# A change to a kernel

A Trainium2 kernel in raw Bass for eight cores. Each change is traced through the code before it is run; then its result is given, and at the end why.

## The inputs

From the reference program:

~~~python
D_MODEL = 1024
BATCH = 1
SEQ = 128
DEPTH = 2
DEC_BATCH = 1
DEC_SEQ = 512
PAST_LEN = 256
GRID_W = 64
HEAD_DIM = 64
RET_HEADS = 4
RWKV_HEADS = 8
MLSTM_HEADS = 4
RET_W = RET_HEADS * HEAD_DIM
RWKV_W = RWKV_HEADS * HEAD_DIM
MLSTM_W = MLSTM_HEADS * HEAD_DIM
MIX_W = RET_W + RWKV_W + MLSTM_W
RWKV_DECAY_RANK = 64
RWKV_A_RANK = 64
RWKV_GATE_RANK = 128
MLSTM_GATES = 2 * 2 * MLSTM_HEADS
RET_IN = 4 * RET_W
RWKV_IN = 3 * RWKV_W + RWKV_DECAY_RANK + RWKV_A_RANK + RWKV_GATE_RANK
MLSTM_IN = 4 * MLSTM_W + MLSTM_GATES
IN_COLS = RET_IN + RWKV_IN + MLSTM_IN
CHUNK = 128
ROPE_BASE = 10000.0
PEER_HEADS = 8
PEER_NKEYS = 128
PEER_EXPERTS = PEER_NKEYS * PEER_NKEYS
PEER_QDIM = 256
PEER_HALF = PEER_QDIM // 2
PEER_TOPK = 16
PEER_BLOCK = 128
DEEPNORM_ALPHA = (2 * DEPTH) ** 0.25
DEEPNORM_BETA = (8 * DEPTH) ** -0.25
LN_EPS = 1e-5
kernel_name = 'hybrid_ret_rwkv7_mlstm_peer_dit_step'
~~~

The reference program's inputs, by name, type and shape, before any split over the cores:

~~~text
x_prompt: float32 [1, 128, 1024]
x_sample: float32 [1, 512, 1024]
c: float32 [1, 1024]
state_ret: float32 [1, 2, 2, 4, 64, 64]
state_rwkv: float32 [1, 2, 2, 8, 64, 64]
state_mlstm_c: float32 [1, 2, 2, 4, 64, 64]
state_mlstm_n: float32 [1, 2, 2, 4, 64]
state_mlstm_m: float32 [1, 2, 2, 4]
c_ctx: float32 [1024]
w_mod: float32 [2, 1024, 6144]
b_mod: float32 [2, 6144]
w_in: float32 [2, 1024, 3856]
w_out: float32 [2, 1024, 1024]
ret_decay: float32 [2, 2, 4]
ret_gn: float32 [2, 2, 256]
rwkv_mu: float32 [2, 1792]
rwkv_w0: float32 [2, 2, 512]
rwkv_w_up: float32 [2, 2, 64, 512]
rwkv_a0: float32 [2, 2, 512]
rwkv_a_up: float32 [2, 2, 64, 512]
rwkv_g_up: float32 [2, 128, 512]
rwkv_kk: float32 [2, 512]
rwkv_ka: float32 [2, 512]
rwkv_rk: float32 [2, 512]
rwkv_gn: float32 [2, 2, 512]
mlstm_conv: float32 [2, 3, 512]
mlstm_gate_bias: float32 [2, 2, 2, 4]
mlstm_gn: float32 [2, 2, 256]
ln1: float32 [2, 2, 1024]
ln2: float32 [2, 2, 1024]
peer_wq: float32 [2, 1024, 2048]
peer_keys: float32 [2, 8, 2, 128, 128]
peer_u: float32 [2, 16384, 1024]
peer_v: float32 [2, 16384, 1024]
~~~

## The kernel

This version passes the check below. Parts that the changes do not touch are left out, as marked.

~~~python
from contextlib import ExitStack
import concourse.bass as bass
from concourse import mybir
P = 128
D_MODEL = 1024
KC = D_MODEL // P
NT = 4
TOK = NT * P
CORES = 8
LAT_CORES = 6
PRE_CORES = CORES - LAT_CORES
OWN_TILES = NT // 2
HALF_CORES = LAT_CORES // 2
HALF = OWN_TILES * P
LAT_ROWS = -(-HALF // HALF_CORES)
PRE_ROWS = P // PRE_CORES
OWN = 88
DEPTH = 2
# ... lines 19 to 23 left out
EXPERTS = P * P
# ... lines 25 to 31 left out
DENSE = NT - 1
TD = DENSE * P
NBATCH = TD // NB
GRP = 4
NGRP = P // GRP
NPRM = 46
AHEAD = GRP - 1
HID = GRP - 1
EXP_AFTER = (9, 17, 26)
# ... lines 41 to 50 stand in the diff
U32 = mybir.dt.uint32
F32R = mybir.dt.float32r
ALU = mybir.AluOpType
ACT = mybir.ActivationFunctionType
AX = mybir.AxisListType.X
ds = bass.ds
def tile(nc, ctx, name, shape, dt=F32):
    return ctx.enter_context(nc.sbuf_tensor(f"{name}_{nc.next_id()}", shape, dt))
class Chain:
    def __init__(self, eng, sem, before=0):
        self.eng, self.sem, self.before, self.n = eng, sem, before, 0
    def inc(self, ins):
        self.n += 1
        ins.then_inc(self.sem, 1)
    def sync(self):
        self.eng.wait_ge(self.sem, self.before + self.n)
    def __call__(self, ins):
        self.inc(ins)
        self.sync()
class Phase:
# ... lines 71 to 79 left out
    def sb(self, name, shape, dt=F32):
        return tile(self.nc, self.ctx, name, shape, dt)
# ... lines 82 to 96 left out
            def _(sp):
                for to, given in loads:
                    sp.dma_start(to, given).then_inc(ph.sem("loaded"), 16)
                sp.wait_ge(ph.sem("loaded"), 16 * len(loads))
        ph.meet()
def build(nc, D):
    with ExitStack() as ctx:
        def sb(name, shape, dt=F32):
            return tile(nc, ctx, name, shape, dt)
        PS = ctx.enter_context(nc.psum_tensor("PS", [P, 8, 512], F32))
        ident = sb("ident", [P, P])
# ... lines 108 to 116 left out
        row_loaded = [ctx.enter_context(nc.semaphore(f"row{b}_loaded")) for b in range(BUFS_DENSE + BUFS_OWN)]
# ... lines 118 to 120 left out
        for layer in range(DEPTH):
            last = layer == DEPTH - 1
            src = X if layer else D["x"]
            with ExitStack() as mixer:
                def mb(name, shape, dt=F32):
                    return tile(nc, mixer, name, shape, dt)
                B = {"chan": mb("chan", [P, CT, COLS]),
# ... lines 128 to 130 left out
                    hh, hl = tile(nc, part, "h_hi", [P, KC, TOK], F32R), tile(nc, part, "h_lo", [P, KC, TOK], F32R)
# ... lines 132 to 137 left out
                B["Y"] = mb("Y", [P, NT, D_MODEL])
# ... lines 139 to 146 left out
            with ExitStack() as ex:
                def eb(name, shape, dt=F32):
                    return tile(nc, ex, name, shape, dt)
                if last:
                    hrow = eb("hrow", [P, D_MODEL])
                    picks = eb("picks", [P, 3, P])
                    with nc.sbuf_tensor("h3T", [P, KC, P], F32) as h3T:
                        normalise(nc, XOWN, h3T, modT, 16, PS, ident, 1)
# ... lines 155 to 161 stand in the diff
                    picks = eb("picks", [P, 3, P])
                    hh, hl = eb("hh", [P, KC, TOK], F32R), eb("hl", [P, KC, TOK], F32R)
                    with nc.sbuf_tensor("h2T", [P, KC, TOK], F32) as h2T:
                        normalise(nc, X, h2T, modT, 16, PS, ident, NT, hh, hl)
                        token_rows(nc, h2T, DENSE, hrow, PS, ident)
                    with nc.sbuf_tensor("slots", [P, 3, TD], F32) as slots:
                        route(nc, D, layer, hh, hl, PS, ident, NT, picks, slots)
                    ffn = eb("ffn", [P, NT, D_MODEL])
                    experts(nc, D, layer, hh, hl, ffn, hrow, picks, row_loaded[:BUFS_DENSE], PS)
                    finish(nc, D, layer, ffn, X, X, grow, PS, ones, NT, (modT, scond, ident))
MOD_W = 2 * D_MODEL
# ... lines 173 to 181 left out
        mm = pe.matmul(PS[0:1, bank + c, :], scond[:, n % KC, :], wm[:, n % 3, c * 512:(c + 1) * 512], start=(n % KC == 0), stop=False)
# ... lines 183 to 200 left out
        mm = pe.transpose(PS[:, 4, j:j + 1], M["mrow"][:, j * P:(j + 1) * P], ident[0:1, 0:1])
# ... lines 202 to 206 left out
def keep_columns(dve, S, cols, modT, first):
# ... lines 208 to 210 left out
    scale = modT[:, first + 8:first + 16]
    dve.tensor_scalar(scale, scale, 1.0, None, ALU.add).then_inc(S("mod_ready"), 1)
    dve.wait_ge(S("mod_ready"), 2)
def normalise(nc, X, hT, modT, first, PS, ident, nt, hi=None, lo=None, columns=None):
    with Phase(nc, "x_loaded stats_ready var_ready root_ready inv_ready norm_ready turned cols_act cols_dve hi_ready lo_ready " + ("cond_loaded silu_ready " + MOD_COLUMNS if columns else "")) as ph:
        S = ph.sem
# ... lines 217 to 226 left out
        def turned(t, k):
# ... lines 228 to 231 left out
        with nc.Block() as block:
            @block.sync
            def _(sp):
                if columns:
                    sp.dma_start(cond[:], D["cond"]).then_inc(S("cond_loaded"), 16)
                    load_columns(sp, S, D, 0, M)
                else:
                    load_rows(sp)
            @block.vector
            def _(dve):
# ... lines 242 to 253 left out
                def norm(t):
                    if t >= 2:
                        dve.wait_ge(S("turned"), t - 1)
                    dve.tensor_scalar(xn[:, t % 2, :], x[:, t, :], mv[:, t, 0:1], rs[:, 1, t:t + 1], ALU.subtract, ALU.mult).then_inc(S("norm_ready"), 1)
# ... lines 258 to 280 left out
            def _(act):
# ... lines 282 to 287 left out
                for t in range(nt):
                    act.wait_ge(S("turned"), t + 1)
                    for k in range(HALF_K):
                        act.activation(hT[:, k, cols(t)], turned(t, k), ACT.Identity,
                                       scale=modT[:, first + 8 + k:first + 9 + k], bias=modT[:, first + k:first + k + 1]).then_inc(S("cols_act"), 1)
# ... lines 293 to 298 left out
            def _(pe):
                if columns:
                    pe.wait_ge(S("silu_ready"), 1)
                    make_columns(pe, S, PS, scond, ident, ones, M)
                    pe.wait_ge(S("mod_ready"), 2)
                for t in range(nt):
                    pe.wait_ge(S("norm_ready"), t + 1)
                    for k in range(KC):
                        mm = pe.transpose(turned(t, k), xn[:, t % 2, k * P:(k + 1) * P], ident[:])
                    mm.then_inc(S("turned"), 1)
        ph.meet()
def project_in(nc, D, layer, hh, hl, B, edge, PS):
    chan, tokm, prm = B["chan"], B["tokm"], B["prm"]
    NCH, TW = len(TOKEN_PARTS), max(w for _, w, _ in TOKEN_PARTS)
    own = layer == DEPTH - 1
# ... lines 314 to 322 left out
    with Phase(nc, "prm_loaded pads_zero wa_loaded wb_loaded ta_loaded tb_loaded hi_ready split acc_ready acc_read tacc_ready tacc_read edge_cut") as ph:
        S = ph.sem
# ... lines 325 to 330 left out
        with nc.Block() as block:
# ... lines 332 to 398 left out
            def _(dve):
# ... lines 400 to 409 left out
                second = chan[:, :, P + 1:P + 2]
# ... lines 411 to 414 left out
def prepare(nc, D, layer, B, modT, scond, grow, PS, ident, ones):
    chan, tokm, prm, kkn, gates = B["chan"], B["tokm"], B["prm"], B["kkn"], B["gates"]
    with Phase(nc, "c_loaded shifted conv_ready silu_done low_done key_ready square_ready sums_ready root_ready z_ready ln_ready "
                   "bias_loaded w0_loaded w1_loaded w2_loaded w_used rows_ready rows_kept cols_ready mod_ready dve_step act_step") as ph:
        S = ph.sem
# ... lines 420 to 435 left out
        with nc.Block() as block:
            @block.sync
            def _(sp):
                for to, given in loads:
                    sp.dma_start(to, given).then_inc(S("c_loaded"), 16)
                sp.dma_start(bmod[:], D["b_mod"][layer][0:1, MOD_W:3 * MOD_W]).then_inc(S("bias_loaded"), 16)
                load_mod(sp, S, D, layer, wm, (1, 2))
# ... lines 443 to 486 left out
            def _(act):
# ... lines 488 to 496 left out
                for part in range(2):
                    act.wait_ge(S("rows_ready"), part + 1)
                    rows = PS[0:1, 4 * part:4 * part + 4, :].rearrange("p b n -> p (b n)")
# ... lines 500 to 527 left out
def rwkv(nc, D, layer, B, keep, PS, ident, ones):
    with ExitStack() as ctx:
        W = {n: tile(nc, ctx, "r_" + n, s) for n, s in {
            "tri": [P, 2, 257],
            "strict": [P, 2, P], "near": [P, 2, P],
            "incl": [P, 2, P], "strictT": [P, 2, P],
            "lvl": [P, 4, P],
            "lora": [P, 2, 512],
# ... lines 536 to 546 left out
        with Phase(nc, "loaded zeroed") as ph:
            with nc.Block() as block:
                @block.sync
                def _(sp):
                    for to, given in loads:
                        sp.dma_start(to, given).then_inc(ph.sem("loaded"), 16)
                    sp.wait_ge(ph.sem("loaded"), 16 * len(loads))
                @block.gpsimd
                def _(pool):
                    zeroed = [B["Y"], B["rwkv_hist"], B["la_hist"], B["m_hist"]]
                    for part in zeroed:
                        pool.memset(part[:], 0.0).then_inc(ph.sem("zeroed"), 1)
                    pool.wait_ge(ph.sem("zeroed"), len(zeroed))
# ... lines 560 to 568 left out
def rwkv_tiles(nc, B, W, PS, ident, ones, keep, slots):
# ... lines 570 to 576 left out
    with Phase(nc, "dve_step " + " ".join(f"{n}{d}" for n in names.split() for d in range(2))) as ph:
        def S(name, d):
            return ph.sem(f"{name}{d}")
# ... lines 580 to 585 left out
        with nc.Block() as block:
            @block.scalar
            def _(act):
                def minus_rhs(half, d):
                    act.wait_ge(S("rh_ready", d), half + 1)
                    act.activation(W["L"][d][:, 0:2, :].rearrange("p j (x n) -> p x j n", x=2), parity(d, 0, HD), ACT.Copy,
                                   scale=-1.0).then_inc(S("rhn_ready", d), 1)
# ... lines 593 to 650 left out
            def _(dve):
                ch = Chain(dve, ph.sem("dve_step"))
                def start_state(d, js):
                    kept = keep[:, ds(steps[d], 1), way[d]]
# ... lines 655 to 679 left out
                for half in range(2):
                    for d in range(2):
                        E, G = W["E"][d], W["G"][d]
# ... lines 683 to 688 left out
                    for d in range(2):
                        L, E, ET = W["L"][d], W["E"][d], W["ET"][d]
# ... lines 691 to 736 left out
            def _(pool):
                for half in range(2):
                    for k, out in enumerate(("E", "ET", "E")):
                        for d in range(2):
                            last = (S("pow_ready", d), 3 * half + 3), (S("zp_ready", d), 3 * half + 3), (S("merge_ready", d), 6 * half + 1)
                            pool.wait_ge(*last[k])
                            pool.tensor_tensor(W[out][d][:], W["L"][d][:], bc(W["lvl"][:, k + 1, :], 1, 4), ALU.mult).then_inc(S("lm_ready", d), 1)
            @block.tensor
            def _(pe):
# ... lines 746 to 760 left out
                def step_out(half, d):
                    KR, G, s0, vt, L = (W[n][d] for n in ("KR", "G", "s0", "vt", "L"))
# ... lines 763 to 804 left out
                for half in range(2):
# ... lines 806 to 822 left out
                    for k in range(4):
                        for d in range(2):
                            E, ET, Z = (W[n][d] for n in ("E", "ET", "Z"))
# ... lines 826 to 877 left out
        def sb(name, shape, dt=F32):
            return tile(nc, ctx, name, shape, dt)
        W = {n: sb("l_" + n, s) for n, s in {
            "cum": [P, 2, P], "negm": [P, 2, P], "dist": [P, 2, P], "pos": [P, 2, 3],
            "rdec": [P, 8], "wret": [P, 2, 4, P], "fret": [P, 2, 3, 4],
            "state": [P, 2, 4, HD + 1],
            "m": [P, 2, 4]}.items()}
# ... lines 885 to 898 left out
                def _(pool):
                    for d in range(2):
                        pool.memset(W["va"][d][:], 1.0).then_inc(S("zeroed"), 1)
                    pool.wait_ge(S("zeroed"), 2)
                @block.sync
                def _(sp):
                    for to, given in loads:
                        sp.dma_start(to, given).then_inc(S("loaded"), 16)
                    sp.wait_ge(S("loaded"), 16 * len(loads))
                @block.scalar
                def _(act):
                    act.wait_ge(S("loaded"), 16 * len(loads))
                    act.activation(W["rdec"][:], W["rdec"][:], ACT.Exp).then_inc(S("lg_ready"), 1)
                    act.wait_ge(S("dist_ready"), 1)
                    act.activation(W["wret"][:], W["wret"][:], ACT.Exp).then_inc(S("w_ready"), 1)
                    act.activation(W["fret"][:], W["fret"][:], ACT.Exp).then_inc(S("w_ready"), 1)
                    act.wait_ge(S("w_ready"), 2)
# ... lines 916 to 950 left out
        S = ph.sem
        with nc.Block() as block:
            @block.gpsimd
            def _(pool):
                for d in dirs:
                    for i, c0 in enumerate((512, ML_V)):
                        pool.tensor_copy(W["va"][d][:, 4 * i:4 * i + 4, 0:HD], tokm[:, ds(tiles[d], 1), c0:c0 + 256].rearrange("p a (h n) -> p (a h) n", h=4)).then_inc(S("v_ready"), 1)
# ... lines 958 to 996 left out
                    dve.tensor_tensor(diag[:], bc(ident[:], 1, 4), bc(c[:], 2, P), ALU.mult).then_inc(S("diag_ready"), 1)
# ... lines 998 to 1096 left out
def mix_out(nc, D, layer, B, src, dst, grow, PS, ident, ones, sel=None, own_idx=None, own_loaded=None):
# ... lines 1098 to 1100 left out
    own = sel is not None
    nt = OWN_TILES if own else NT
    outs, ys = (1, nt) if own else (nt, 2)
    with Phase(nc, SEMS) as ph:
        S = ph.sem
        W = {n: ph.sb("m_" + n, s) for n, s in {
            "wo": [P, KC, D_MODEL], "gup": [P, 512], "gn": [P, 2, D_MODEL], "ln": [P, 2, D_MODEL], "hsel": [P, 2],
            "gb": [P, D_MODEL], "x": [P, D_MODEL], "y": [P, ys, D_MODEL], "sq": [P, D_MODEL], "T": [P, KC, P],
            "rk": [P, 4, P], "sil": [P, 256], "og": [P, 256], "bon": [P, 8],
            "mean": [P, 16], "var": [P, 2, 16], "st": [P, 2, 6], "mv": [P, 2, 4]}.items()}
# ... lines 1111 to 1113 left out
        with nc.Block() as block:
# ... lines 1115 to 1158 left out
            def _(act):
# ... lines 1160 to 1173 left out
                def second(t):
# ... lines 1175 to 1187 left out
            def _(pe):
# ... lines 1189 to 1199 left out
                def turn(t):
# ... lines 1201 to 1203 left out
                    for k in range(KC):
                        turned, cols = PS[:, 6 + k // 4, (k % 4) * P:(k % 4 + 1) * P], slice(k * P, (k + 1) * P)
# ... lines 1206 to 1236 left out
            def _(dve):
# ... lines 1238 to 1265 left out
                def second(t):
# ... lines 1267 to 1292 left out
def route(nc, D, layer, hh, hl, PS, ident, nt, picks, slots=None):
    with ExitStack() as ctx:
        iota = tile(nc, ctx, "iota", [P, P])
        with ExitStack() as c2:
# ... lines 1297 to 1301 left out
            with Phase(nc, "e_ready exp_ready slots_ready slots_kept turned dve_step u0_loaded u1_loaded uhi_ready u_split h_ready gelu_ready "
                           "ahead0_stored ahead1_stored ahead2_stored ahead3_stored") as ph:
                K = {n: ph.sb("k_" + n, s, dt) for n, s, dt in (
# ... lines 1305 to 1315 left out
def queries_own(nc, D, layer, hT, scores, iota, PS):
    BUFS = 4
    with Phase(nc, "k_loaded acc_ready q_ready s_ready s_read " + " ".join(f"w{b}_loaded" for b in range(BUFS))) as ph:
        S = ph.sem
# ... lines 1320 to 1324 left out
            def _(sp):
                for g in range(16):
                    if g >= BUFS:
                        sp.wait_ge(S("acc_ready"), g - BUFS + 1)
                    sp.dma_start(wt[:, g % BUFS], D["wq"][layer, g]).then_inc(S(f"w{g % BUFS}_loaded"), 16)
                    if g == 0:
                        sp.dma_start(keys[:], D["keys"][layer]).then_inc(S("k_loaded"), 16)
                        sp.dma_start(iota[:], D["c_iota"]).then_inc(S("k_loaded"), 16)
# ... lines 1333 to 1369 left out
        S = ph.sem
# ... lines 1371 to 1377 left out
            def _(sp):
                sp.dma_start(keys[:], D["keys"][layer]).then_inc(S("k_loaded"), 16)
                sp.dma_start(iota[:], D["c_iota"]).then_inc(S("k_loaded"), 16)
                for i in range(0, 8):
                    for b in range(2):
                        sp.wait_ge(S("split"), i * 2 + b + 1)
                        sp.dma_start(wt[:, b], D["wq"][layer, i * 2 + b]).then_inc(S(WL[b]), 16)
# ... lines 1385 to 1415 left out
            def _(pool):
                pool.sem_inc(S("split"), 2)
                for i in range(0, 8):
                    for b in range(2):
                        pool.wait_ge(S("hi_ready"), i * 2 + b + 1)
                        pool.tensor_tensor(wl[:, b], wt[:, b], wh[:, b].bitcast(F32), ALU.subtract).then_inc(S("split"), 1)
            @block.scalar
            def _(act):
                for i in range(0, 8):
                    for b in range(2):
                        act.wait_ge(S(WL[b]), i * 16 + 16)
                        act.wait_ge(S("acc_ready"), i * 2 + b + 1)
                        act.activation(wh[:, b], wt[:, b], ACT.Copy).then_inc(S("hi_ready"), 1)
# ... lines 1429 to 1450 left out
def top_pairs(nc, D, ph, K, scores, slots, picks, iota, PS, ident, nt, ahead):
    S = ph.sem
    NEG = -3.0e38
    with nc.Block() as block:
# ... lines 1455 to 1471 left out
        def _(pool):
            for h in range(NGRP if ahead else 0):
                pool.wait_ge(S("uhi_ready"), h + 1)
                pool.tensor_tensor(K["ul"][:, h % 2].rearrange("p k n -> p (k n)"), K["u"][:, h % 2, :],
                                   K["uh"][:, h % 2].rearrange("p k n -> p (k n)").bitcast(F32), ALU.subtract).then_inc(S("u_split"), 1)
# ... lines 1477 to 1502 left out
        def _(dve):
# ... lines 1504 to 1525 left out
            def best(t):
# ... lines 1527 to 1537 left out
                ch.inc(dve.tensor_scalar(K["hi"][:], K["ti"][:], 3, None, ALU.logical_shift_right))
                ch(dve.tensor_scalar(K["lo"][:], K["ti"][:], 2, None, ALU.logical_shift_right))
                dve.tensor_tensor(tv[:], tv[:], bc(K["max"][:], 2, TOPK), ALU.subtract).then_inc(S("e_ready"), 1)
                at, row, start = K["at"][:], K["row"][:], K["start"][:]
                ch.inc(dve.tensor_copy(row, K["hi"][:]))
                ch(dve.tensor_copy(start, K["lo"][:]))
# ... lines 1544 to 1563 left out
                    ch(dve.tensor_tensor(K["one"][:], bc(hl[:, x].rearrange("p h k -> p (h k)"), 2, TOPK), bc(iota[:, 0:TOPK], 1, P), ALU.is_equal))
                    ch(dve.tensor_tensor(one4, one4, bc(i2[:, :, x, :], 2, TOPK), ALU.mult))
                    ch(dve.tensor_reduce(sl[:, x, :], K["one"][:], AX, ALU.add))
                dve.wait_ge(S("exp_ready"), t + 1)
                ch(dve.tensor_reduce(K["sum"][:], tv[:], AX, ALU.add))
                ch(dve.reciprocal(K["sum"][:], K["sum"][:]))
                dve.tensor_tensor(sl[:, 2, :].rearrange("p (h k) -> p h k", h=8), tv[:], bc(K["sum"][:], 2, TOPK), ALU.mult).then_inc(S("slots_ready"), 1)
# ... lines 1571 to 1604 left out
def spread(nc, D, slots, iota, PS):
    OCT = 8
    SLOTS = 4
    SETS = NB // OCT
    QB = NB // 4
    with Phase(nc, "cur_ready eq_ready a_ready b_ready w_ready w_read s0_stored s1_stored") as ph:
        S = ph.sem
        cur = ph.sb("cur", [P, 2, 3, NB])
        A, Bh = ph.sb("A", [P, SLOTS, OCT, P]), ph.sb("Bh", [P, SLOTS, OCT, P])
        Wt = ph.sb("Wt", [P, 2, P, NB])
        with nc.Block() as block:
            @block.scalar
            def _(act):
                for b in range(2):
                    act.sem_inc(S(f"s{b}_stored"), 16)
                def load(n, b):
                    act.activation(cur[:, b], slots[:, :, ds(n * NB, NB)], ACT.Copy).then_inc(S("cur_ready"), 1)
                def evacuate(i, b):
                    act.wait_ge(S(f"s{b}_stored"), i * 16 + 16)
                    for q in range(QB):
                        act.wait_ge(S("w_ready"), i * 2 * QB + b * QB + q + 2 * SLOTS + 1)
                        act.activation(Wt[:, b, :, 4 * q:4 * q + 4], PS[:, q % 8, :].rearrange("p (t e) -> p e t", t=4), ACT.Copy).then_inc(S("w_read"), 1)
# ... lines 1627 to 1636 left out
            def _(dve):
                dve.sem_inc(S("w_ready"), 2 * SLOTS)
                for i in range(0, NBATCH // 2):
                    for b in range(2):
                        dve.wait_ge(S("cur_ready"), i * 2 + b + 1)
                        for n in range(SETS):
                            s = (b * SETS + n) % SLOTS
                            rows = slice(n * OCT, (n + 1) * OCT)
                            dve.wait_ge(S("w_ready"), i * 2 * QB + b * QB + 2 * n + 2)
                            dve.tensor_tensor(A[:, s], bc(cur[:, b, 0, rows], 2, P), bc(iota[:], 1, OCT), ALU.is_equal).then_inc(S("eq_ready"), 1)
                            dve.tensor_tensor(Bh[:, s], bc(cur[:, b, 1, rows], 2, P), bc(iota[:], 1, OCT), ALU.is_equal).then_inc(S("b_ready"), 1)
            @block.gpsimd
            def _(pool):
                for i in range(0, NBATCH // 2):
                    for b in range(2):
                        for n in range(SETS):
                            s = (b * SETS + n) % SLOTS
                            pool.wait_ge(S("eq_ready"), i * 2 * SETS + b * SETS + n + 1)
                            pool.tensor_tensor(A[:, s], A[:, s], bc(cur[:, b, 2, n * OCT:(n + 1) * OCT], 2, P), ALU.mult).then_inc(S("a_ready"), 1)
# ... lines 1656 to 1671 left out
            def _(sp):
                for i in range(0, NBATCH // 2):
                    for b in range(2):
                        sp.wait_ge(S("w_read"), i * 2 * QB + (b + 1) * QB + 8)
                        sp.dma_start(D["wts"][i * 2 + b], Wt[:, b]).then_inc(S(f"s{b}_stored"), 16)
                for b in range(2):
                    sp.wait_ge(S(f"s{b}_stored"), 16 * (NBATCH // 2) + 16)
        ph.meet()
def experts(nc, D, layer, hh, hl, ffn, hrow, picks, row_loaded, PS):
    UB = 3
    SEMS = ("u0_loaded u1_loaded u2_loaded v0_loaded v1_loaded v2_loaded v3_loaded g_loaded a0_loaded a1_loaded uhi_ready u_split vhi_ready v_split v_last_split h_ready gelu_ready "
            "wf_ready whi_ready w_split o_ready o_read dve_step ")
    with Phase(nc, SEMS + GATHERED) as ph:
        S = ph.sem
        u = ph.sb("u", [P, UB, KC * P])
        uh, ul = ph.sb("uh", [P, 2, KC, P], F32R), ph.sb("ul", [P, 2, KC, P], F32R)
        v = ph.sb("v", [P, GRP, D_MODEL])
        vh, vl = ph.sb("vh", [P, GRP, D_MODEL], F32R), ph.sb("vl", [P, GRP, D_MODEL], F32R)
        g = ph.sb("g", [P, NBATCH, GRP, NB])
# ... lines 1691 to 1700 stand in the diff
        def tile_of(h):
            return h // HID * GRP + h % HID
        with nc.Block() as block:
            @block.sync
            def _(sp):
                for i in range(NGRP):
                    for e in range(GRP):
                        if e < HID:
# ... lines 1709 to 1717 left out
                        sp.dma_start(v[:, e, :], pv[:, t, :]).then_inc(S(f"v{e}_loaded"), 16)
# ... lines 1719 to 1724 left out
            def _(pe):
                def hidden(h):
                    pe.wait_ge(S("u_split"), h + 1)
                    if h >= 2:
                        pe.wait_ge(S("gelu_ready"), h - 1)
# ... lines 1730 to 1754 left out
            def _(act):
                def u_hi(h):
# ... lines 1757 to 1759 left out
                    act.activation(uh[:, h % 2].rearrange("p k n -> p (k n)"), u[:, h % UB, :], ACT.Copy).then_inc(S("uhi_ready"), 1)
                def step(i, e):
                    t, h = i * GRP + e, i * HID + e
                    if e < HID:
# ... lines 1764 to 1768 left out
                        act.activation(ge[:, h % 2, :], PS[:, h % 2, 0:TD], ACT.Gelu).then_inc(S("gelu_ready"), 1)
# ... lines 1770 to 1774 left out
                    act.activation(vh[:, e, :], v[:, e, :], ACT.Copy).then_inc(S("vhi_ready"), 1)
                    act.wait_ge(S("wf_ready"), t + 1)
                    act.activation(wh[:, e, :], wf[:, e % 2, :], ACT.Copy).then_inc(S("whi_ready"), 1)
# ... lines 1778 to 1782 left out
            def _(pool):
                pool.memset(ffn[:, 0:DENSE, :], 0.0).then_inc(S("o_read"), 1)
                for acc in (W["out"], W["sum"][:]):
                    pool.memset(acc, 0.0).then_inc(S("acc_zero"), 1)
                pool.wait_ge(S("index_ready"), 1)
                for n in range(ROWS):
                    fetch_row(pool, S, D, W, n)
                for i in range(NGRP):
                    for e in range(LAST):
                        pool.wait_ge(S("vhi_ready"), i * GRP + e + 1)
                        pool.tensor_tensor(vl[:, e, :], v[:, e, :], vh[:, e, :].bitcast(F32), ALU.subtract).then_inc(S("v_split"), 1)
# ... lines 1794 to 1797 left out
            def _(dve):
                def u_lo(h):
                    dve.wait_ge(S("uhi_ready"), h + 1)
                    b = h % 2
                    dve.tensor_tensor(ul[:, b].rearrange("p k n -> p (k n)"), u[:, h % UB, :], uh[:, b].rearrange("p k n -> p (k n)").bitcast(F32),
                                      ALU.subtract).then_inc(S("u_split"), 1)
                def add_outputs(i):
                    dve.wait_ge(S("o_read"), i * OT + 1)
                    row = i * ROWS
                    for o in range(OT):
# ... lines 1808 to 1810 left out
                        row = upto
                        dve.wait_ge(S("o_ready"), i * OT + o + 1)
                        acc = ffn[:, o // 2, (o % 2) * 512:(o % 2 + 1) * 512]
                        dve.tensor_tensor(acc, acc, PS[:, 4 + o % 4, :], ALU.add).then_inc(S("o_read"), 1)
                def step(i, e):
# ... lines 1816 to 1820 left out
                    if e < HID:
                        dve.wait_ge(S("gelu_ready"), h + 1)
# ... lines 1823 to 1825 left out
                        act = ga[:, i % 2, :]
                    dve.wait_ge(S("g_loaded"), i * 16 + 16)
                    if t >= 2:
                        dve.wait_ge(S("w_split"), t - 1)
                    dve.tensor_tensor(wf[:, e % 2, :].rearrange("p (n t) -> p n t", t=NB), act.rearrange("p (n t) -> p n t", t=NB),
                                      g[:, :, e, :], ALU.mult).then_inc(S("wf_ready"), 1)
                    if e == LAST:
                        dve.wait_ge(S("vhi_ready"), t + 1)
# ... lines 1834 to 1846 stand in the diff
    with Phase(nc, "turned kept") as ph:
        S = ph.sem
        with nc.Block() as block:
            @block.tensor
            def _(pe):
                for k in range(KC):
                    mm = pe.transpose(PS[:, k // 4, (k % 4) * P:(k % 4 + 1) * P], hT[:, k, t * P:(t + 1) * P], ident[:])
                mm.then_inc(S("turned"), 1)
            @block.scalar
            def _(act):
                act.wait_ge(S("turned"), 1)
                act.activation(hrow[:], PS[:, 0:2, :].rearrange("p b n -> p (b n)"), ACT.Copy).then_inc(S("kept"), 1)
# ... lines 1859 to 1958 stand in the diff
        S = ph.sem
        W = {n: ph.sb("f_" + n, s) for n, s in {"x": [P, nt, D_MODEL], "ln": [P, 2, D_MODEL], "st": [P, 2, 6], "mv": [P, nt, 4],
                                                 "gb": [P, D_MODEL]}.items()}
        if following:
            modT, scond, ident = following
            M = mod_tiles(ph)
        with nc.Block() as block:
            @block.sync
            def _(sp):
                for t in range(nt):
                    sp.dma_start(W["x"][:, t, :], src[t]).then_inc(S("x_loaded"), 16)
                sp.dma_start(W["ln"][:], row_bc(D["ln2"], layer)).then_inc(S("w_loaded"), 16)
                if following:
                    load_columns(sp, S, D, layer + 1, M)
            @block.tensor
            def _(pe):
                for i in range(2):
                    mm = pe.matmul(PS[:, 6 + i, :], ones[0:1, :], grow[:, 1, i * 512:(i + 1) * 512], start=True, stop=True)
                mm.then_inc(S("gb_made"), 1)
                if following:
                    make_columns(pe, S, PS, scond, ident, ones, M)
            @block.scalar
            def _(act):
                act.wait_ge(S("gb_made"), 1)
                act.activation(W["gb"][:], PS[:, 6:8, :].rearrange("p b n -> p (b n)"), ACT.Copy).then_inc(S("gbs_ready"), 1)
                for t in range(nt):
                    act.wait_ge(S("var_ready"), t + 1)
                    act.activation(W["mv"][:, t, 2:3], W["mv"][:, t, 2:3], ACT.Sqrt).then_inc(S("root_ready"), 1)
                for t in range(nt):
                    act.wait_ge(S("row_ready"), t + 1)
                    act.dma_start(dst[t], ffn[:, t, :]).then_inc(S("stored"), 16)
                act.wait_ge(S("stored"), 16 * nt)
            @block.gpsimd
            def _(pool):
                for t in range(nt):
                    pool.wait_ge(S("gbs_ready"), 1)
                    pool.tensor_tensor(ffn[:, t, :], ffn[:, t, :], W["gb"][:], ALU.mult).then_inc(S("scaled"), 1)
                pool.wait_ge(S("w_loaded"), 16)
                for t in range(nt):
                    pool.wait_ge(S("norm_ready"), t + 1)
                    pool.tensor_tensor(ffn[:, t, :], ffn[:, t, :], W["ln"][:, 0, :], ALU.mult).then_inc(S("gain_done"), 1)
                    pool.wait_ge(S("gain_done"), t + 1)
                    pool.tensor_tensor(ffn[:, t, :], ffn[:, t, :], W["ln"][:, 1, :], ALU.add).then_inc(S("row_ready"), 1)
            @block.vector
            def _(dve):
                ch = Chain(dve, S("dve_step"))
                dve.wait_ge(S("x_loaded"), 16 * nt)
                for t in range(nt):
                    dve.wait_ge(S("scaled"), t + 1)
                    ch(dve.scalar_tensor_tensor(ffn[:, t, :], W["x"][:, t, :], ALPHA, ffn[:, t, :], ALU.mult, ALU.add))
                    norm_rows(dve, S, ch, ffn[:, t, :], W["st"], W["mv"][:, t], t)
                if following:
                    turn_rows(dve, S, PS, modT, M)
# ... lines 2012 to 2040 left out
def core_constants(np, core):
# ... lines 2042 to 2044 left out
    own = own_rows(np, core)
# ... lines 2046 to 2059 left out
def core_layouts(np, I, core):
    L = DEPTH
    latent = core < LAT_CORES
    A = {}
# ... lines 2064 to 2072 left out
    def turned(a):
# ... lines 2074 to 2076 left out
    rw, ret, mc, mn, mm = [turned(a) for a in state]
# ... lines 2078 to 2084 left out
    A["prm"] = np.concatenate([
        cols(I["rwkv_mu"], 14), turned(I["rwkv_a0"]).reshape(L, 2, 4, P).transpose(0, 3, 1, 2).reshape(L, P, 8),
        cols(I["rwkv_kk"], 4), cols(I["rwkv_ka"], 4), cols(I["rwkv_rk"], 4),
        turned(I["mlstm_conv"]).reshape(L, 3, 4, P).transpose(0, 3, 2, 1).reshape(L, P, 12)], -1)
    A["gbias"] = np.repeat(turned(I["mlstm_gate_bias"]).reshape(L, 1, 16), P, 1)
    A["lora"] = turned(np.concatenate([I["rwkv_w_up"], I["rwkv_a_up"]], 2)).transpose(0, 2, 1, 3)
    A["w0"] = turned(I["rwkv_w0"]).reshape(L, 1, 2, 512)
    A["ret_decay"] = turned(I["ret_decay"]).reshape(L, 8)
    return {n: np.ascontiguousarray(a) for n, a in A.items()}
def layouts(np, I):
    L = DEPTH
    A = {}
    A["b_mod"] = I["b_mod"].reshape(L, 1, -1)
    A["w_mod"] = I["w_mod"]
    w = I["w_in"].reshape(L, KC, P, -1)
    ch = np.concatenate([w[..., 1024:2816], w[..., 2816:3328]], -1).reshape(L, KC, P, CT, P)
    A["w_ch"] = ch.transpose(0, 3, 2, 1, 4)
    A["w_out"] = I["w_out"]
    A["g_up"] = I["rwkv_g_up"]
    A["gn"] = np.concatenate([I["ret_gn"], I["rwkv_gn"], I["mlstm_gn"]], -1)
    A["ln1"], A["ln2"] = I["ln1"], I["ln2"]
# ... lines 2106 to 2113 stand in the diff
def kernel(**inputs):
    import numpy as np
    import concourse.bacc as bacc
    from concourse.bass_utils import run_bass_kernel_spmd as run
    I = {n: np.asarray(a) for n, a in inputs.items()}
    shared = {**layouts(np, I), **constants(np)}
    maps = [{**shared, **core_layouts(np, I, core), **core_constants(np, core)} for core in range(CORES)]
    nc = bacc.Bacc("TRN2", target_bir_lowering=False, num_devices=CORES)
    D = {n: nc.dram_tensor(n, a.shape, U32 if n == "c_own" else F32, kind="ExternalInput").ap() for n, a in maps[0].items()}
# ... lines 2123 to 2126 left out
    own = [out[c]["y"][0, :min(LAT_ROWS, HALF - c % HALF_CORES * LAT_ROWS)] for c in range(LAT_CORES)]
    latent = np.concatenate([*own[:HALF_CORES], np.concatenate(own[HALF_CORES:])[::-1]])
    prompt = np.concatenate([out[LAT_CORES + c]["y"][0, :PRE_ROWS] for c in range(PRE_CORES)])
# ... lines 2130 to 2132 left out
        both = [np.stack([a[i, 0 if i < DEPTH - 1 else NT - OWN_TILES], a[i, NT - 1]]) for i in range(DEPTH)]
        both = np.moveaxis(np.stack(both), 1, axis)
# ... lines 2135 to 2142 left out
~~~

## The check

Each version is built for the chip and then run in the instruction-level simulator with its race detector on. The run must end, and the outputs must be finite and agree with the reference within bounds. A version can fail by a data race, a semaphore race, a deadlock, NaN or inf, wrong values, a read of memory that it has not written, or a refusal by the build. The simulator fills memory that was never written with NaN and refuses most reads of bytes that still belong to an earlier tile.

## Change 1, to the kernel above

~~~diff
--- before.py
+++ after.py
@@ -41,10 +41,9 @@
 TURN_AFTER = (17, 27)
 CAND_ROWS = ((0, 0, 1, 16), (16, 1, 4, 8), (40, 4, 8, 4), (56, 8, 16, 1))
 CANDS = 64
-PE_EVERY = 4
 HALF_K = KC // 2
 BUFS_DENSE = 8
-BUFS_OWN = 16
+BUFS_OWN = 14
 EPS = 1e-5
 ALPHA = (2 * DEPTH) ** 0.25
 F32 = mybir.dt.float32
@@ -155,7 +154,7 @@
                         token_rows(nc, h3T, 0, hrow, PS, ident)
                         route(nc, D, layer, h3T, None, PS, ident, 1, picks)
                     ffn = eb("ffn", [P, 1, D_MODEL])
-                    gathered(nc, D, layer, hrow, picks, ffn[:, 0, :], row_loaded[BUFS_DENSE:], PS, ident)
+                    gathered(nc, D, hrow, picks, ffn[:, 0, :], row_loaded[BUFS_DENSE:], PS, ident)
                     finish(nc, D, layer, ffn, XOWN, D["y"], grow, PS, ones, 1, None)
                 else:
                     hrow = eb("hrow", [P, D_MODEL])
@@ -1691,10 +1690,10 @@
         ge, wf = ph.sb("ge", [P, 2, TD]), ph.sb("wf", [P, 2, TD])
         ga = ph.sb("ga", [P, 2, TD])
         wh, wl = ph.sb("wh", [P, GRP, TD], F32R), ph.sb("wl", [P, GRP, TD], F32R)
-        W = gather_tiles(ph, hrow, picks, ffn[:, DENSE, :], P, row_loaded, 2 * P)
+        W = gather_tiles(ph, hrow, picks, ffn[:, DENSE, :], row_loaded)
         ROWS = 2 * P // NGRP
         ut, wts = D["ut"], D["wts"]
-        pv = D["pv"].rearrange("(l a e) n -> l a e n", l=DEPTH, a=P)[layer]
+        pv = D["pv"].rearrange("(a e) n -> a e n", a=P)
         OT = 2 * DENSE
         NHID = NGRP * HID
         LAST = GRP - 1
@@ -1834,13 +1833,13 @@
                         dve.tensor_tensor(vl[:, e, :], v[:, e, :], vh[:, e, :].bitcast(F32), ALU.subtract).then_inc(S("v_last_split"), 1)
                     dve.wait_ge(S("whi_ready"), t + 1)
                     dve.tensor_tensor(wl[:, e, :], wf[:, e % 2, :], wh[:, e, :].bitcast(F32), ALU.subtract).then_inc(S("w_split"), 1)
-                expert_numbers(dve, S, Chain(dve, S("dve_step")), W, layer)
+                expert_numbers(dve, S, Chain(dve, S("dve_step")), W)
                 u_lo(0)
                 for i in range(NGRP):
                     for e in range(GRP):
                         step(i, e)
                 add_outputs(NGRP - 1)
-                join_sums(dve, S, W, PS)
+                join_sums(dve, S, W)
                 dve.wait_ge(S("o_read"), NGRP * OT + 1)
         ph.meet()
 def token_rows(nc, hT, t, hrow, PS, ident):
@@ -1859,100 +1858,128 @@
                 act.wait_ge(S("kept"), 1)
         ph.meet()
 GATHERED = "index_ready dots dots_gelu weight_ready added acc_zero "
-def gather_tiles(ph, hrow, picks, out, rows, row_loaded, pe_every):
+def gather_tiles(ph, hrow, picks, out, row_loaded):
     bufs = len(row_loaded)
     W = {n: ph.sb("x_" + n, [P, P]) for n in ("number", "dot", "weight")}
     W |= {"index": ph.sb("x_index", [P, P], U32), "ring": ph.sb("x_ring", [P, bufs, D_MODEL]), "sum": ph.sb("x_sum", [P, D_MODEL])}
-    W |= {"hrow": hrow, "picks": picks, "out": out, "rows": slice(0, rows), "bufs": bufs, "row_loaded": row_loaded, "pe_every": pe_every}
+    W |= {"hrow": hrow, "picks": picks, "out": out, "bufs": bufs, "row_loaded": row_loaded}
     return W
 def fetch_row(pool, S, D, W, n):
     b, free = n % W["bufs"], n - W["bufs"] + 1
     if free > 0:
         pool.wait_ge(S("dots"), min(free, P))
     if free > P:
-        by_pe = (free - P) // W["pe_every"]
-        pool.wait_ge(S("added"), free - P - by_pe)
-        if by_pe:
-            pool.wait_ge(S("pe_added"), by_pe)
-    where = bass.IndirectOffsetOnAxis(W["index"][W["rows"], n % P:n % P + 1], 0)
-    pool.indirect_dma_start(W["ring"][W["rows"], b, :], None, D["pu" if n < P else "pv"], where).then_inc(W["row_loaded"][b], 16)
-def expert_numbers(dve, S, ch, W, layer):
+        pool.wait_ge(S("added"), free - P)
+    where = bass.IndirectOffsetOnAxis(W["index"][:, n % P:n % P + 1], 0)
+    pool.indirect_dma_start(W["ring"][:, b, :], None, D["pu" if n < P else "pv"], where).then_inc(W["row_loaded"][b], 16)
+def expert_numbers(dve, S, ch, W):
     ch(dve.memset(W["dot"][:], 0.0))
     ch(dve.scalar_tensor_tensor(W["number"][:], W["picks"][:, 0, :], float(P), W["picks"][:, 1, :], ALU.mult, ALU.add))
-    ch(dve.tensor_scalar(W["number"][:], W["number"][:], float(layer * EXPERTS), None, ALU.add))
     dve.tensor_copy(W["index"][:], W["number"][:]).then_inc(S("index_ready"), 1)
 def dot_gelu(act, S, W):
     act.wait_ge(S("dots"), P)
     act.activation(W["dot"][:], W["dot"][:], ACT.Gelu).then_inc(S("dots_gelu"), 1)
-def of_pe(W, s):
-    return s % W["pe_every"] == W["pe_every"] - 1
 def use_row(dve, S, W, n):
-    r, b = W["rows"], n % W["bufs"]
-    row = W["ring"][r, b, :]
+    b = n % W["bufs"]
+    row = W["ring"][:, b, :]
     if n == P:
         dve.wait_ge(S("dots_gelu"), 1)
         dve.tensor_tensor(W["weight"][:], W["dot"][:], W["picks"][:, 2, :], ALU.mult).then_inc(S("weight_ready"), 1)
         dve.wait_ge(S("weight_ready"), 1)
         dve.wait_ge(S("acc_zero"), 2)
-    if n >= P and of_pe(W, n - P):
-        return
     dve.wait_ge(W["row_loaded"][b], 16 * (n // W["bufs"] + 1))
     if n < P:
-        dve.tensor_tensor_reduce(row, row, W["hrow"][r, :], 1.0, 0.0, ALU.mult, ALU.add, W["dot"][r, n:n + 1]).then_inc(S("dots"), 1)
+        dve.tensor_tensor_reduce(row, row, W["hrow"][:], 1.0, 0.0, ALU.mult, ALU.add, W["dot"][:, n:n + 1]).then_inc(S("dots"), 1)
     else:
         s = n - P
-        before = s - s // W["pe_every"]
-        acc = (W["out"], W["sum"])[before % 2][r]
-        if before >= 2:
-            dve.wait_ge(S("added"), before - 1)
-        dve.scalar_tensor_tensor(acc, row, W["weight"][r, s:s + 1], acc, ALU.mult, ALU.add).then_inc(S("added"), 1)
-def join_sums(dve, S, W, PS):
-    r, own = W["rows"], P - P // W["pe_every"]
-    dve.wait_ge(S("added"), own)
-    dve.tensor_tensor(W["out"][r], W["out"][r], W["sum"][r, :], ALU.add).then_inc(S("added"), 1)
-    dve.wait_ge(S("added"), own + 1)
-    if own < P:
-        dve.wait_ge(S("pe_added"), P - own)
-        dve.tensor_tensor(W["out"][r], W["out"][r], PS[r, 0:2, :].rearrange("p b n -> p (b n)"), ALU.add).then_inc(S("added"), 1)
-        dve.wait_ge(S("added"), own + 2)
-def gathered(nc, D, layer, hrow, picks, out, row_loaded, PS, ident):
-    with Phase(nc, GATHERED + "dve_step diag_ready pe_added") as ph:
+        acc = (W["out"], W["sum"][:])[s % 2]
+        if s >= 2:
+            dve.wait_ge(S("added"), s - 1)
+        dve.scalar_tensor_tensor(acc, row, W["weight"][:, s:s + 1], acc, ALU.mult, ALU.add).then_inc(S("added"), 1)
+def join_sums(dve, S, W):
+    dve.wait_ge(S("added"), P)
+    dve.tensor_tensor(W["out"], W["out"], W["sum"][:], ALU.add).then_inc(S("added"), 1)
+    dve.wait_ge(S("added"), P + 1)
+def gathered(nc, D, hrow, picks, out, row_loaded, PS, ident):
+    BUFS = len(row_loaded)
+    with Phase(nc, "turned kept index_ready zeroed h_hi h_lo one_ready told dots gelu_ready weight_ready added") as ph:
         S = ph.sem
-        W = gather_tiles(ph, hrow, picks, out, OWN, row_loaded, PE_EVERY)
-        diag = ph.sb("x_diag", [P, 2, OWN])
-        r = W["rows"]
-        turns = [s for s in range(P) if of_pe(W, s)]
+        number, index = ph.sb("x_number", [P, P]), ph.sb("x_index", [P, P], U32)
+        second, gate = ph.sb("x_second", [P, P]), ph.sb("x_gate", [P, P])
+        ring = ph.sb("x_ring", [P, BUFS, 2 * D_MODEL])
+        hi, lo = ph.sb("x_hi", [P, D_MODEL], F32R), ph.sb("x_lo", [P, D_MODEL], F32R)
+        one = ph.sb("x_one", [P, P], F32R)
+        dot, act_of = ph.sb("x_dot", [P, OWN]), ph.sb("x_act", [P, OWN])
+        spot = ph.sb("x_spot", [P, 2, 2 * OWN])
+        told = lambda n: PS[:, 2 * (n % 2):2 * (n % 2) + 2, :].rearrange("p b n -> p (b n)")
+        sums = PS[0:OWN, 4:6, :]
+        u_row = lambda n: ring[:, n % BUFS, 0:D_MODEL]
+        v_row = lambda n, c: ring[:, n % BUFS, D_MODEL + c * 512:D_MODEL + (c + 1) * 512]
         with nc.Block() as block:
             @block.gpsimd
             def _(pool):
-                for acc in (out, W["sum"][:]):
-                    pool.memset(acc, 0.0).then_inc(S("acc_zero"), 1)
-                pool.wait_ge(S("index_ready"), 1)
-                for n in range(2 * P):
-                    fetch_row(pool, S, D, W, n)
+                pool.memset(spot[:], 0.0).then_inc(S("zeroed"), 1)
+                pool.wait_ge(S("index_ready"), 2)
+                for n in range(OWN):
+                    if n >= BUFS:
+                        pool.wait_ge(S("added"), n - BUFS + 1)
+                    pool.indirect_dma_start(ring[:, n % BUFS, :], None, D["puv"], bass.IndirectOffsetOnAxis(index[:, n:n + 1], 0)).then_inc(row_loaded[n % BUFS], 16)
+            @block.tensor
+            def _(pe):
+                def tell(n):
+                    if n >= 2:
+                        pe.wait_ge(S("dots"), n - 1)
+                    for c in range(2):
+                        for i, half in enumerate((hi, lo)):
+                            mm = pe.matmul(PS[:, 2 * (n % 2) + c, :], one[:, n:n + 1].to_broadcast([P, P]), half[:, c * 512:(c + 1) * 512],
+                                           start=(i == 0), stop=(i == 1))
+                    mm.then_inc(S("told"), 1)
+                for i in range(3):
+                    mm = pe.transpose(PS[:, 6, i * P:(i + 1) * P], picks[:, i, :], ident[:])
+                mm.then_inc(S("turned"), 1)
+                pe.wait_ge(S("one_ready"), 1)
+                pe.wait_ge(S("h_lo"), 1)
+                tell(0)
+                tell(1)
+                for n in range(OWN):
+                    if n + 2 < OWN:
+                        tell(n + 2)
+                    pe.wait_ge(S("weight_ready"), n + 1)
+                    pe.wait_ge(row_loaded[n % BUFS], 16 * (n // BUFS + 1))
+                    for c in range(2):
+                        mm = pe.matmul(sums[:, c, :], spot[:, n % 2, OWN - n:2 * OWN - n], v_row(n, c), start=(n == 0), stop=(n == OWN - 1))
+                    mm.then_inc(S("added"), 1)
             @block.vector
             def _(dve):
-                expert_numbers(dve, S, Chain(dve, S("dve_step")), W, layer)
-                for n in range(2 * P):
-                    use_row(dve, S, W, n)
-                join_sums(dve, S, W, PS)
+                dve.wait_ge(S("kept"), 1)
+                dve.scalar_tensor_tensor(number[:], PS[:, 6, 0:P], float(P), second[:], ALU.mult, ALU.add).then_inc(S("index_ready"), 1)
+                dve.wait_ge(S("index_ready"), 1)
+                dve.tensor_copy(index[:], number[:]).then_inc(S("index_ready"), 1)
+                dve.wait_ge(S("h_hi"), 1)
+                dve.tensor_tensor(lo[:], hrow[:], hi[:].bitcast(F32), ALU.subtract).then_inc(S("h_lo"), 1)
+                for n in range(OWN):
+                    dve.wait_ge(S("told"), n + 1)
+                    dve.wait_ge(row_loaded[n % BUFS], 16 * (n // BUFS + 1))
+                    dve.tensor_tensor_reduce(u_row(n), u_row(n), told(n), 1.0, 0.0, ALU.mult, ALU.add, dot[:, n:n + 1]).then_inc(S("dots"), 1)
+                dve.wait_ge(S("added"), OWN)
+                dve.tensor_copy(out[0:OWN], sums.rearrange("p b n -> p (b n)")).then_inc(S("dots"), 1)
+                dve.wait_ge(S("dots"), OWN + 1)
             @block.scalar
             def _(act):
-                dot_gelu(act, S, W)
-                act.wait_ge(S("weight_ready"), 1)
-                for i, s in enumerate(turns):
-                    if i >= 2:
-                        act.wait_ge(S("pe_added"), i - 1)
-                    act.activation(diag[r, i % 2, :], ident[r, r], ACT.Copy, scale=W["weight"][r, s:s + 1]).then_inc(S("diag_ready"), 1)
-            @block.tensor
-            def _(pe):
-                for i, s in enumerate(turns):
-                    b = (P + s) % W["bufs"]
-                    pe.wait_ge(W["row_loaded"][b], 16 * ((P + s) // W["bufs"] + 1))
-                    pe.wait_ge(S("diag_ready"), i + 1)
-                    for c in range(2):
-                        mm = pe.matmul(PS[r, c, :], diag[r, i % 2, :], W["ring"][r, b, c * 512:(c + 1) * 512], start=(i == 0), stop=(i == len(turns) - 1))
-                    mm.then_inc(S("pe_added"), 1)
+                act.activation(hi[:], hrow[:], ACT.Copy).then_inc(S("h_hi"), 1)
+                act.activation(one[:], ident[:], ACT.Copy).then_inc(S("one_ready"), 1)
+                act.wait_ge(S("turned"), 1)
+                act.activation(second[:], PS[:, 6, P:2 * P], ACT.Copy).then_inc(S("kept"), 1)
+                act.activation(gate[:], PS[:, 6, 2 * P:3 * P], ACT.Copy).then_inc(S("kept"), 1)
+                act.wait_ge(S("kept"), 2)
+                act.wait_ge(S("zeroed"), 1)
+                for n in range(OWN):
+                    act.wait_ge(S("dots"), n + 1)
+                    act.activation(act_of[:, n:n + 1], dot[:, n:n + 1], ACT.Gelu).then_inc(S("gelu_ready"), 1)
+                    act.wait_ge(S("gelu_ready"), n + 1)
+                    if n >= 2:
+                        act.wait_ge(S("added"), n - 1)
+                    act.activation(spot[:, n % 2, OWN:OWN + 1], act_of[:, n:n + 1], ACT.Copy, scale=gate[:, n:n + 1]).then_inc(S("weight_ready"), 1)
         ph.meet()
 def finish(nc, D, layer, ffn, src, dst, grow, PS, ones, nt, following):
     with Phase(nc, "x_loaded w_loaded gb_made gbs_ready scaled var_ready root_ready norm_ready gain_done row_ready stored dve_step " + (MOD_COLUMNS if following else "")) as ph:
@@ -2106,8 +2133,8 @@
     A["wq"] = I["peer_wq"].reshape(L, KC, P, 16, P).transpose(0, 3, 2, 1, 4)
     A["keys"] = I["peer_keys"].reshape(L, 16, P, P).transpose(0, 3, 1, 2)
     A["ut"] = I["peer_u"][0].reshape(P, NGRP, GRP, KC, P).transpose(1, 4, 2, 3, 0)
-    A["pu"] = I["peer_u"].reshape(L * EXPERTS, D_MODEL)
-    A["pv"] = I["peer_v"].reshape(L * EXPERTS, D_MODEL)
+    A["pu"], A["pv"] = I["peer_u"][0], I["peer_v"][0]
+    A["puv"] = np.concatenate([I["peer_u"][1], I["peer_v"][1]], -1)
     return {n: np.ascontiguousarray(a) for n, a in A.items()}
 OUTS = {"y": (1, P, D_MODEL), "o_rwkv": (DEPTH, P, NT, 2, 4, HD), "o_la": (DEPTH, P, NT, 2, 4, HD + 1), "o_m": (DEPTH, NT, 2, 4)}
 SCRATCH = {"x_work": (NT, P, D_MODEL), "x_own": (1, P, D_MODEL), "wts": (NBATCH, P, P, NB), "ahead": (NGRP, P, TD)}
~~~

### Trace

1. The diff, in order.
 - Constants: `PE_EVERY` goes and `BUFS_OWN` becomes 14.
 - Call: `gathered` loses `layer`.
 - Experts: `gather_tiles` loses `rows` and `pe_every`, and `pv` is the 16384-row table of layer 0.
 - Helpers: `expert_numbers` loses the layer offset; `fetch_row`, `use_row` and `join_sums` lose the PE share.
 - `gathered` is rewritten: partitions now carry the 128 picks and columns carry the 88 tokens. Banks 0-3 hold the told row, 4-5 the sums, 6 the transposes. The ring is [P,14,2048].
 - Layouts: `pu` and `pv` become layer 0 only, and `puv` joins both tables of layer 1.

2. Dense helpers. Before, `pe_every` was 2P, so `by_pe` was `(free - P) // 256`, always 0 since free is at most 249. `added` thresholds are therefore unchanged. Before, `own` was `P - P // 256` = 128, matching `dve.wait_ge(S("added"), P)`. Slices `[:, ...]` equal the old `slice(0, P)`. The offset was `0 * EXPERTS`. `W["out"]` is still zeroed in `experts` by `pool.memset(acc, 0.0)`. Equivalent.

3. Tables. "(a e) n" with a=128 gives e=128 on 16384 rows; the dense layer is layer 0. `D["puv"]` has rows of 2048 floats, u first, matching `u_row` (0:1024) and `v_row` (1024 onward). Layer 1 needs no offset. Correct.

4. Space in the own layer. Ring 14*8192 = 114688 B; `hi` and `lo` 8192; `number`, `index`, `second`, `gate`, `one` 2560; `dot` and `act_of` 704; `spot` 1408. The sum is 127552 B, plus `hrow`, `picks`, `ffn` 9728: about 134 KiB. The dense phase alone holds `hh`/`hl` 32 KiB, ffn 16, v/vh/vl 48, ring 32, and u/uh/ul 28 beside others, and it fits. The new total is well below that one.

5. Row semaphores. `row_loaded[BUFS_DENSE:]` has 14 entries. Token 0 waits 16 on slot 0; token 14 goes to slot 0 after `added >= 1` and waits 32; token 87 is slot 3, waits 16*7 = 112. `added` n+1 follows `weight_ready`, which follows `dots`, so both DVE's use of `u_row` and PE's of `v_row` are finished before the slot is refilled. No mixed increments.

6. Told row. `one[:, n:n+1].to_broadcast([P, P])` is the stationary operand, so every output partition gets row n of hi plus lo. `tell(2)` waits `dots >= 1` before rewriting banks 0-1; `tell(87)` waits `dots >= 86`, which covers token 85. PE reaches `tell(n + 2)` needing `dots` n+1, which needs `told` n+1, already issued, and the load of row n, whose gather from n = 14 on waits for `added` >= n-13, issued by PE at an earlier token. No cycle. `tensor_tensor_reduce` has one PSUM input and one SBUF input, which is legal.

7. Sum. In window `OWN - n : 2*OWN - n`, column `OWN` sits at position n: n=0 gives 88:176, position 0; n=87 gives 1:89, position 87. All other columns are zero from the memset, waited through `zeroed`. Rewriting `spot[:, n % 2]` waits `added >= n - 1`, so token n-2 is complete. Start at n=0 opens banks 4 and 5 separately, and the told groups never touch those banks. The accumulation survives.

8. Transposes and bank 6. PE writes three blocks and increments `turned`. ScalarE reads columns P:2P, `kept` becomes 1, then it reads 2P:3P. DVE does `dve.wait_ge(S("kept"), 1)` and reads `PS[:, 6, 0:P]`. Can the two overlap? Nothing orders DVE's read against ScalarE's second read, and both are in bank 6 over all quadrants. The Trainium skill's PSUM page says that two engines in one bank and quadrant collide even when both only read, at disjoint columns too. This is a real hazard on the chip. Whether the race detector counts two reads is not settled by the printed lines.

9. The other operands. `second` is complete before `kept` reaches 1; `number` is waited before `index`; `gate` is waited by `kept >= 2`; `lo` follows `h_hi`; `act_of` is waited by `gelu_ready`. GpSimd touches only SBUF. Nothing is open here.

10. Removed blocks. The old `gathered` began with `for acc in (out, W["sum"][:])` and `pool.memset(acc, 0.0)`, which wrote all 128 partitions of `out`. What writes rows 88-127 now? The only write in the new function is `dve.tensor_copy(out[0:OWN], ...)` with OWN = 88. The caller creates `ffn = eb("ffn", [P, 1, D_MODEL])` immediately before and writes nothing into it.

11. First reads of those rows. `finish` follows with nt=1. Its Pool block runs `pool.tensor_tensor(ffn[:, t, :], ffn[:, t, :], W["gb"][:], ALU.mult)` over all 128 partitions. Partitions 88 to 127 of `ffn`, 4096 bytes each, are read with no write under that name. The DVE blend, `norm_rows` and the store `act.dma_start(dst[t], ffn[:, t, :])` also cover all partitions.

12. What those bytes hold. `hrow` and `picks` come first, then `h3T` [P, 8, 128], 4096 B per partition, is opened and closed. `ffn` is also 4096 B per partition and is allocated next; with stack-like allocation it takes the bytes of `h3T`. They were written as `h3T`, so they still belong to an earlier tile; elsewhere they would be either such bytes or NaN fill. The host keeps at most 86 rows for latent cores and 64 for prompt cores, so final values would not show it, but the read itself is what the simulator refuses. No printed line closes this.

13. Weighing. The read of rows 88-127 of `ffn` in `finish` happens on every schedule. The bank 6 overlap comes earlier in time but is a pair of reads, so its detection is less sure. The arithmetic, slot reuse and accumulation appear sound. The forecast is a refused read of `ffn` bytes left from an earlier tile, with a bank conflict as the next possibility.

Verdict before the run: it reads memory that it has not written, or goes out of bounds (chance of passing: 10 in 100).

### Result

The version failed with a data race.

~~~text
PsumBankConflict: PSUM bank conflict (core 0): DVE READ(PS) and the earlier Activation READ(PS) both use PSUM bank 6, partitions 0-31, and nothing orders them: the earlier instruction is Activation instruction #1541 and engine DVE is only synchronized with Activation instructions through #1540.
Prior Instruction I-26956 : ACT Activation out=[dt.float32@x_gate_25527_set:[[128, 128], [1, 128]]] in=[dt.float32@PS_set+3328:[[4096, 128], [1, 128]], 0, 1, 0] func=ActivationFunctionType.Copy  update:S[kept_25513]++1
Current Instruction I-26678 : DVE TensorScalarPtr wait:S[kept_25513]>=1 out=[dt.float32@x_number_25524_set:[[128, 128], [1, 128]]] in=[dt.float32@PS_set+3072:[[4096, 128], [1, 128]], 128, dt.float32@x_second_25526_set:[[128, 128], [1, 128]]] op0=AluOpType.mult reverse0=False op1=AluOpType.add reverse1=False apply_transpose=False is_tensor_scalar_addr=False is_scalar_tensor_tensor=True is_tensor_tensor_scan=False negate_second_output=False  update:S[index_ready_25514]++1
~~~

## Trying a fix

Step 8 found it: #1541 is ScalarE's `gate` read of bank 6, while DVE's `number` read, after `kept` >= 1, is synchronized only through #1540. A wait for 2 orders both reads. Steps 10 to 12's missing write of `ffn` rows 88-127 needs restoring too.

~~~diff
--- before.py
+++ after.py
@@ -1920,4 +1920,5 @@
             def _(pool):
                 pool.memset(spot[:], 0.0).then_inc(S("zeroed"), 1)
+                pool.memset(out, 0.0).then_inc(S("zeroed"), 1)
                 pool.wait_ge(S("index_ready"), 2)
                 for n in range(OWN):
@@ -1952,5 +1953,5 @@
             @block.vector
             def _(dve):
-                dve.wait_ge(S("kept"), 1)
+                dve.wait_ge(S("kept"), 2)
                 dve.scalar_tensor_tensor(number[:], PS[:, 6, 0:P], float(P), second[:], ALU.mult, ALU.add).then_inc(S("index_ready"), 1)
                 dve.wait_ge(S("index_ready"), 1)
@@ -1963,4 +1964,5 @@
                     dve.tensor_tensor_reduce(u_row(n), u_row(n), told(n), 1.0, 0.0, ALU.mult, ALU.add, dot[:, n:n + 1]).then_inc(S("dots"), 1)
                 dve.wait_ge(S("added"), OWN)
+                dve.wait_ge(S("zeroed"), 2)
                 dve.tensor_copy(out[0:OWN], sums.rearrange("p b n -> p (b n)")).then_inc(S("dots"), 1)
                 dve.wait_ge(S("dots"), OWN + 1)
@@ -1973,5 +1975,5 @@
                 act.activation(gate[:], PS[:, 6, 2 * P:3 * P], ACT.Copy).then_inc(S("kept"), 1)
                 act.wait_ge(S("kept"), 2)
-                act.wait_ge(S("zeroed"), 1)
+                act.wait_ge(S("zeroed"), 2)
                 for n in range(OWN):
                     act.wait_ge(S("dots"), n + 1)
~~~

With `kept` >= 2 DVE starts after both ScalarE reads of bank 6, and ScalarE needs nothing from DVE before them, so no cycle arises. The Pool memset fills all of `ffn` before the copy overwrites 88 rows; both waiters on `zeroed` ask for its full count of 2. No space is added. The remaining risk is a fault in the token loop, which the early stop never reached, such as the broadcast stationary operand. Chance of passing: 82 in 100.

The patched version passed the check.

The run confirms the patched version, with the wait for `kept` at 2 and the fill of `ffn` together; it was not run on a chip. The patch cures the bank 6 fault and gives up the overlap of the `number` and `gate` reads. No run tested either edit alone, so the runs do not show that the fill is needed; that rests on the printed lines. One `zeroed` wait is spare: ScalarE's wait for 2 already orders VectorE's final copy through `weight_ready` and `added`.

## Why change 1 failed

The rule that decides is on the Trainium skill's PSUM page, and the message applies it: two engines on one bank and quadrant conflict, reads against reads included. Before the change ScalarE read only SBUF in `gathered`, and VectorE read banks 0-1 after `pe_added`.

By that page a chip would be harmed if the reads overlap: colliding reads raise `PSUM_COLLISION` and mostly return wrong data. This kernel on a chip: not run.

The trace in hindsight. Step 8 found the exact pair but left open whether two reads count, and step 13 ranked it second as "less sure". The page cited in step 8 already includes reads against reads, and the check was stated to have a race detector. The missing order holds on every schedule and comes before `finish`, so it is met first.

The fault of steps 10 to 12 has no closing line in the failing version: rows 88 to 127 of `ffn` are never written before `finish` reads them. The run stopped earlier, so that failure was never shown. The patched version has `pool.memset(out, 0.0)` and `dve.wait_ge(S("zeroed"), 2)` before the final copy, so the rows are written there.

Step 2 gives `free` as at most 249. With n = 255 and 8 buffers it is 248; `by_pe` is still 0.

To carry over. When two engines access the same PSUM bank in the same quadrant of 32 partitions, check that semaphores order each access of one engine against each access of the other, reads against reads and disjoint columns included. Rank such an unordered pair by where it stands in the program, ahead of faults in a later phase.
